# A change to a kernel

A Trainium2 kernel in raw Bass. Each change is traced through the code before it is run; then its result is given, and at the end why.

## The inputs

From the reference program:

~~~python
D_MODEL = 1024
BATCH = 1
SEQ = 512
DEPTH = 1
GDN_HEADS = 8
GDN_DK = 128
GDN_DV = 128
GDN_CONV = 4
CHUNK = 64
SC_WIDTH = D_MODEL
SC_CONV = 3
D_FF_RAW = (8 * D_MODEL + 2) // 3
D_FF = (D_FF_RAW + 255) // 256 * 256
EPS = 1e-6
N_MOD = 6
QK_W = GDN_HEADS * GDN_DK
V_W = GDN_HEADS * GDN_DV
QKV_W = 2 * QK_W + V_W
Q_OFF = 0
K_OFF = Q_OFF + QK_W
V_OFF = K_OFF + QK_W
Z_OFF = V_OFF + V_W
A_OFF = Z_OFF + V_W
BETA_OFF = A_OFF + GDN_HEADS
SCB_OFF = BETA_OFF + GDN_HEADS
SCC_OFF = SCB_OFF + SC_WIDTH
SCX_OFF = SCC_OFF + SC_WIDTH
GA_OFF = SCX_OFF + SC_WIDTH
GB_OFF = GA_OFF + D_MODEL
IN_COLS = GB_OFF + D_MODEL
DEPTH_2 = 2
N_MIXERS = 4
NORM_EPS = 1e-6
ROPE_THETA = 10000.0
HEAD_DIM = 64
NEG_INF = -1e30
POOL_WINDOWS = (2, 4, 8, 16)
POOL_GROUP = D_MODEL // len(POOL_WINDOWS)
DIFF_HEADS = D_MODEL // (2 * HEAD_DIM)
DIFF_SUBLN_EPS = 1e-5
Q_BLOCK = 128
LRU_WIDTH = D_MODEL
LRU_BLOCKS = D_MODEL // HEAD_DIM
LRU_BLOCK_DIM = LRU_WIDTH // LRU_BLOCKS
LRU_CONV = 4
def setup_inputs(seed=0):
    out = dict(first_inputs(seed))
    for name, value in second_inputs(seed + 1).items():
        if name != "x":
            out[name + "_2"] = value
    return out
def setup_inputs(seed=0):
    import zlib
    import numpy as np
    out = dict(_drawn_inputs(seed))
    spreads = {}
    factors = {'norm1_w': 6.455,
     'gdn_norm_w': 64.0,
     'norm2_w': 64.0,
     'diff_lam_q1_2': 4.619,
     'diff_lam_k1_2': 3.298,
     'diff_lam_k2_2': 2.911,
     'ffn_conv_b_2': 4.737,
     'gdn_a_log': 3.138}
    for name, (base, spread) in spreads.items():
        noise = np.random.default_rng([zlib.crc32(name.encode()), seed]).standard_normal(out[name].shape)
        drawn = base * np.exp(spread * noise) if base else spread * noise
        out[name] = jnp.asarray(drawn.astype(out[name].dtype))
    for name, factor in factors.items():
        out[name] = (out[name] * factor).astype(out[name].dtype)
    return out
~~~

## The kernel

This version passes the check below. Parts that the changes do not touch are left out, as marked.

~~~python
from contextlib import ExitStack
import numpy as np
import concourse.bass as bass
from concourse import mybir
F32, F32R, I32 = mybir.dt.float32, mybir.dt.float32r, mybir.dt.int32
ALU = mybir.AluOpType
ACT = mybir.ActivationFunctionType
AX_X = mybir.AxisListType.X
MULT, ADD, SUB = ALU.mult, ALU.add, ALU.subtract
P = 128
T = 512
D = 1024
KD = D // P
NC = T // P
H = 8
FF = 2816
KF = FF // P
UPS = KF // 2
# ... lines 19 to 21 left out
LEVELS = 6
EPS = 1e-6
# ... lines 24 to 33 left out
V_FCW = (256, 384)
# ... lines 35 to 37 left out
C_FREQ, C_SIGN, C_MEAN, C_INVD, C_ZERO = C_COL, C_COL + 1, C_COL + 2, C_COL + 3, C_COL + 4
TWO_PI = (6.28125, 0.0019350051879882812, 3.0199157663e-07)
FORBIDDEN = -1e4
MAGIC = 12582912.0
S_HALF, S_GNW, S_PI2, S_SUB, S_LAM = 0, 1, 2, 3, 4
S_DT = 5
S_MS, S_RSTD, S_KSQ, S_KSS, S_KN = 8, 12, 16, 20, 24
# ... lines 45 to 50 stand in the diff
    s, c = np.arange(P)[:, None], np.arange(P)[None, :]
    tile = np.zeros((P, C_COL + 8), np.float32)
    tile[:, C_ID:C_ID + P] = s == c
    tile[:, C_ONE:C_ONE + P] = 1.0
    tile[:, C_UP:C_UP + P] = c >= s
# ... lines 56 to 60 left out
    tile[:, C_MEAN] = 1.0 / P
    tile[:, C_INVD] = 1.0 / D
    masks = np.zeros((P, LEVELS, P), np.float32)
    for n in range(LEVELS):
# ... lines 65 to 80 left out
    def __init__(self, n0, step=0, i=0):
        self.n0, self.step, self.i = n0, step, i
        self.slot, self.raw = n0 % RING, n0 % 2
        self.before = n0 + step * i
# ... lines 85 to 99 left out
class Stream:
    def __init__(self):
        self.tiles, self.outs = 0, [0] * 8
    def stage(self, tiles, banks, times=1):
        s = Stage(self.tiles, tiles, tuple(self.outs), tuple(banks), times)
        self.tiles += tiles * times
# ... lines 106 to 135 stand in the diff
for _n in range(NC):
    ATT_DVE += [f"max{_n + 1}", f"neg{_n + 1}"] if _n + 1 < NC else []
    ATT_DVE += ["v_lo"] if _n == 1 else []
    ATT_DVE += [f"recip{_n}", f"lam{_n}", f"second{_n}", f"a{_n}"]
    ATT_DVE += [f"turn_lo{_n - 2}"] if _n >= 2 else []
ATT_DVE += ["turn_lo2", "turn_lo3", "mean", "scale", "lo"]
ATT_FILL = {"scores1": 1, "scores2": 1, "scores3": 1, "turn0": 1, "turn1": 1, "turn2": 1, "turn3": 1, "pv": 2, "sums": 1, "rows": 2}
ATT_LAST = {"scores1": 6, "scores2": 6, "scores3": 6, "turn0": 6, "turn1": 6, "turn2": 5, "turn3": 5, "pv": 6, "sums": 5, "rows": 5}
assert sum(ATT_FILL.values()) == 12 and sum(ATT_LAST.values()) == KD * (H - 1)
def ahead_of_heads(steps):
    return 4 if steps is DVE_STEPS else 1
def step(steps, name, h):
    return len(steps) * h + (ahead_of_heads(steps) + 1 + steps.index(name))
def heads(steps, h):
    return len(steps) * h + ahead_of_heads(steps)
def last_head(name, h):
    return heads(DVE_STEPS, h) - len(DVE_STEPS[DVE_STEPS.index(name) + 1:])
def block_kernel(nc, a, out):
# ... lines 154 to 178 left out
    SCALED_NORMS = (N_MIX, N_FFN, N_OUT1)
    LATE_NORMS = (N_FFN0, N_ATT, N_FFN1)
    def split_base(r):
        return KD * SPLIT_NORMS.index(r)
# ... lines 183 to 188 stand in the diff
        place = [(nc.sbuf_base + 63) // 64 * 64]
        def sb(name, shape, dt=F32, at=None):
            size = int(np.prod(shape[1:])) * 4
            off = place[0] if at is None else at
            if at is None:
                place[0] += size
            assert off + size <= nc.sbuf_usable_end, (name, off + size, nc.sbuf_usable_end)
            return nc.alloc_sbuf_tensor_at(name, list(shape), dt, offset=off)
# ... lines 197 to 202 left out
        h_lo = sb("h_lo", [P, KD, T], F32R)
        cst = sb("cst", [P, C_COL + 8])
        masks = sb("masks", [P, LEVELS, P])
        vec = sb("vec", [P, 4 * P])
        mod = sb("mod", [P, 64])
# ... lines 208 to 214 stand in the diff
        b_tok = sb("b_tok", [P, NC, 16])
        bh_tok = sb("bh_tok", [P, NC, 16])
        work = place[0] = (place[0] + 63) // 64 * 64
        sq_sum = sb("sq_sum", [P, T])
        sq_tmp = sb("sq_tmp", [P, T])
# ... lines 220 to 222 left out
        ident, ones = cst[:, C_ID:C_ID + P], cst[:, C_ONE:C_ONE + P]
        one_col = cst[:, C_ONE:C_ONE + 1]
        inv_d_col = cst[:, C_INVD:C_INVD + 1]
# ... lines 226 to 235 left out
        names = ["q_s", "k_s", "v_s", "z_g", "th", "cc", "dec", "low_d", "low", "qk_t", "q_g", "u_t", "x_t",
                 "y_t", "k_beg", "k_dec", "v_b", "q_sq", "dia"]
        gd = {n: sb("gd_" + n, [P, T], at=work + 2048 * j) for j, n in enumerate(names)}
        gd["cx"] = gd["th"]
        low_part = (gd["low_d"], gd["dia"])
        ada_w = sb("ada_w", [P, 2, KD // 2, P], at=work + 2048 * len(names))
        ada_s = sb("ada_s", [P, 6, P], at=work + 2048 * len(names) + 4096)
        assert work + 2048 * len(names) + 4096 + 3072 <= end - 65536
# ... lines 244 to 253 left out
        names = ["swap", "rot", "v_f", "o_s", "o_n", "o_sq"]
        at = {n: sb("at_" + n, [P, T], at=wide + 2048 * j) for j, n in enumerate(names)}
        at.update({n: sb("at_" + n, [P, T], at=wide + 4096 * KF + 2048 * j) for j, n in enumerate(("cos", "sin"))})
# ... lines 257 to 259 left out
        at.update({n: sb("at_" + n, [P, T], F32R, at=wide + 2048 * (6 + j)) for j, n in enumerate(split_names)})
# ... lines 261 to 263 left out
        at_lo = sb("a_t_lo", [P, NC, T], F32R, at=wide + 2048 * 22)
        ao_hi = sb("ao_hi", [P, H, T], F32R, at=wide + 2048 * 26)
        ao_lo = sb("ao_lo", [P, H, T], F32R, at=wide + 2048 * 34)
        lam_in = masks[0:1, 0:2].rearrange("o c (e d) -> o c e d", e=2)
        o_tok = sb("o_tok", [P, NC, D], at=h_hi_at)
        ps = ctx.enter_context(nc.psum_tensor("ps", [P, 8, T], F32))
        def bank(b):
            return ps[:, b, :]
        def part_z(v, p):
            return v[:, T * p:T * p + T]
        def chunks(v):
            return v.rearrange("p (n c) -> p n c", n=NC)
        def part(v, n):
            return v[:, P * n:P * n + P]
        def spread(col):
            return col.unsqueeze(2).to_broadcast([P, NC, P])
        def every(tile128):
            return tile128.unsqueeze(1).to_broadcast([P, NC, P])
        def col4(c):
            return small[:, c:c + NC]
        def dyn(buf, m):
            if isinstance(m, int):
                return buf[:, m]
            return buf[:, bass.ds(m, 1), :].rearrange("p o t -> p (o t)")
        def col(buf, c):
            return buf[:, c:c + 1] if isinstance(c, int) else buf[:, bass.ds(c, 1)]
        def head_cols(tok, c):
            if isinstance(c, int):
                return tok[:, :, c]
            return tok[:, :, bass.ds(c, 1)].rearrange("p n o -> p (n o)")
# ... lines 294 to 311 left out
        g_pe, g_dve, g_act, g_pool = sem("g_pe"), sem("g_dve"), sem("g_act"), sem("g_pool")
        cv_act, cv_dve, sc_dve = sem("cv_act"), sem("cv_dve"), sem("sc_dve")
# ... lines 314 to 432 left out
        def _(pool):
            minus_half = small[:, S_HALF:S_HALF + 1].to_broadcast([P, NC])
            done = {"own": 0, "sum": 0}
            def add_square(m):
                if m == 0:
                    nc.gpsimd.tensor_tensor(sq_sum[:], x[:, m], x[:, m], MULT).then_inc(sq_done, 1)
                else:
                    pool.wait_ge(sq_done, done["sum"])
                    nc.gpsimd.tensor_tensor(sq_tmp[:], x[:, m], x[:, m], MULT).then_inc(sq_own, 1)
                    done["own"] += 1
                    pool.wait_ge(sq_own, done["own"])
                    nc.gpsimd.tensor_tensor(sq_sum[:], sq_sum[:], sq_tmp[:], ADD).then_inc(sq_done, 1)
                done["sum"] += 1
            def factor(r):
                pool.wait_ge(n_dve, r + 1)
                nc.gpsimd.tensor_tensor(col4(S_RSTD), col4(S_MS), minus_half, ALU.pow).then_inc(n_pool, 1)
# ... lines 449 to 457 left out
            def ada_load(h, j, half):
                ks = slice(4 * half, 4 * half + 4)
                src = w_ada[:, ks, bass.ds(h * (4 * P) + (2 * D + j * P), P)] if j < 4 else \
                    w_ada_f[:, ks, bass.ds(h * (2 * P) + (j - 4) * P, P)]
                nc.gpsimd.dma_start(ada_w[:, half], src).then_inc(ada_land[half], 16)
            def head(h, more):
                own = [42 * h + 1]
                def add(dst, a, b, op=ADD):
                    nc.gpsimd.tensor_tensor(dst, a, b, op).then_inc(ada_own, 1)
                    own[0] += 1
                    pool.wait_ge(ada_own, own[0])
                def modulation(j, half):
# ... lines 470 to 473 left out
                    add(w[:, 0] if half else ada_s[:, j], w[:, 0], w[:, 1])
                    if half:
                        add(ada_s[:, j], ada_s[:, j], w[:, 0])
# ... lines 477 to 481 left out
                pool.wait_ge(g_dve, step(DVE_STEPS, "kss", h))
                nc.gpsimd.tensor_tensor(col4(S_KN), col4(S_KSS), minus_half, ALU.pow).then_inc(g_pool, 1)
                modulation(0, 1)
                pool.wait_ge(g_pe, heads(PE_STEPS, h))
                pool.wait_ge(g_dve, step(DVE_STEPS, "lower", h))
                for n in range(LEVELS):
                    if n >= 2:
                        pool.wait_ge(g_pe, step(PE_STEPS, f"y{n - 2}", h))
                    nc.gpsimd.tensor_tensor(chunks(low_part[n % 2][:]), chunks(gd["low"][:]), every(masks[:, n]), MULT)\
                      .then_inc(g_pool, 1)
                    if n >= 1:
                        modulation((n + 1) // 2, (n + 1) % 2)
                for n in range(LEVELS + 1, 12):
                    modulation(n // 2, n % 2)
# ... lines 496 to 501 stand in the diff
            pool.sem_inc(ada_own, 1)
            for half in range(2):
                ada_load(0, 0, half)
            with pool.Fori(0, H - 1) as h:
# ... lines 506 to 517 left out
            nc.gpsimd.tensor_tensor(col4(S_POOL), col4(S_MS), minus_half, ALU.pow).then_inc(pl_rstd, 1)
# ... lines 519 to 521 left out
            def att_head(h):
                pool.wait_ge(t_dve, step(ATT_DVE, "mean", h))
                nc.gpsimd.tensor_tensor(col4(S_ON), col4(S_OMS), minus_half, ALU.pow).then_inc(t_pool, 1)
# ... lines 525 to 530 left out
        def _(act):
# ... lines 532 to 543 left out
            def weighted(m):
                b, before = DOWN[0].out(m % 4, m // 4)
                act.wait_ge(out_used[b], before + 1)
                nc.scalar.activation(h_hi[:, m], x[:, m], ACT.Copy, scale=col(wsc[:, W_GAIN], m)).then_inc(pl_hi, 1)
                if m >= 3:
                    act.wait_ge(pl_scaled, m - 2)
                nc.scalar.activation(tmp[:, 2 + m % 2] if m else scaled_sq, x[:, m], ACT.Square,
                                     scale=col(wsc[:, 2], m)).then_inc(pl_sq, 1)
            def shifted(m):
                act.wait_ge(n_t, m + 1)
                nc.scalar.activation(x[:, m], tmp[:, 2 + m % 2], ACT.Identity, bias=col(mod, SHF + m)).then_inc(n_ht, 1)
# ... lines 555 to 558 left out
            def unnormed_hi(r, gain, m):
                nc.scalar.activation(h_hi[:, m], x[:, m], ACT.Copy, scale=col(vec, gain + m)).then_inc(n_hi, 1)
# ... lines 561 to 563 left out
            def square(r, m):
                if m >= 6:
                    act.wait_ge(fsq_add, (KD - 2) * DVE_SUMS.index(r) + 1)
                nc.scalar.activation(tmp[:, m % 6], x[:, m], ACT.Square).then_inc(fsq_act, 1)
            def square_last(stage):
                b, before = stage.out(3, 1)
                act.wait_ge(out_used[b], before + 1)
                nc.scalar.activation(tmp[:, 5], x[:, KD - 1], ACT.Square).then_inc(sq_last, 1)
            def final_weighted(m):
# ... lines 573 to 576 left out
                nc.scalar.activation(tmp[:, m % 4], x[:, m], ACT.Copy, scale=col(vec, V_FIN + m)).then_inc(fin_x, 1)
# ... lines 578 to 581 left out
            def second_half():
                act.wait_ge(fin_pe, KD)
                act.wait_ge(n_pool, N_OUT2 + 1)
                for n in range(NC):
                    nc.scalar.activation(o_tok[:, n, T:2 * T], bank(3 + n), ACT.Copy, scale=small[:, S_RSTD + n:S_RSTD + n + 1])\
                      .then_inc(fin_act, 1)
            act.dma_start(cst[:], a["const_tile"]).then_inc(cst_in, 16)
# ... lines 589 to 594 left out
            nc.scalar.activation(cact[:, 0], vec[:, V_C:V_C + KD], ACT.Tanh, scale=0.5).then_inc(pro_act, 1)
# ... lines 596 to 600 left out
            for n in range(NC):
                squares = nc.scalar.activation(o_tok[:, n], x_tok[:, n], ACT.Square,
                                               accum_out=small[:, S_SQX + n:S_SQX + n + 1])
# ... lines 604 to 607 left out
            shifted_hi(N_MIX, lambda m: col(mod, SH1 + m))
# ... lines 609 to 614 left out
            nc.scalar.activation(ab[1][:], ab[1][:], ACT.Exp, scale=-1.0).then_inc(ab_act, 1)
            act.wait_ge(ab_in, 32)
            nc.scalar.activation(alog[:], alog[:], ACT.Exp).then_inc(ab_act, 1)
            def conv_tap(stage, t, i, n, hh):
                b, before = stage.out(t, i)
                act.wait_ge(tile_done, stage.tile(t, i).before + 1)
                nc.scalar.activation(conv_bufs[n][:], bank(b), ACT.Copy, scale=col(vec, hh + (V_CONV + 72 + 8 * n)))\
                  .then_inc(cv_act, 1)
            def conv_tanh(stage, t, i, n, hh):
                b, before = stage.out(t, i)
                act.wait_ge(out_used[b], before + 1)
                if not (isinstance(hh, int) and hh == 0 and n == 0):
                    act.wait_ge(cv_dve, 10 * hh + 3 * n)
                nc.scalar.activation(gd["th"][:], conv_bufs[n][:], ACT.Tanh, scale=0.5).then_inc(cv_act, 1)
            def z_tile(stage, t, i, hh):
                b, before = stage.out(t, i)
                act.wait_ge(tile_done, stage.tile(t, i).before + 1)
                nc.scalar.activation(gd["z_g"][:], bank(b), ACT.Copy, scale=small[:, S_GNW:S_GNW + 1]).then_inc(cv_act, 1)
                act.wait_ge(cv_dve, 10 * hh + 9)
                nc.scalar.activation(gd["th"][:], bank(b), ACT.Tanh, scale=0.5).then_inc(out_used[b], 1)
            conv_bufs = [gd[n] for n in ("q_s", "k_s", "v_s")]
            act.wait_ge(ab_dve, AB_LINKS)
            act.sem_inc(g_act, 1)
# ... lines 638 to 643 left out
            def second_gate(m):
# ... lines 645 to 647 left out
                nc.scalar.activation(gb_t[:, m], bank(b), ACT.Tanh, scale=0.5).then_inc(out_used[b], 1)
            def head(stage, i, h):
# ... lines 650 to 652 left out
                def after_pe(name):
                    act.wait_ge(g_pe, step(PE_STEPS, name, h))
                def after_dve(name):
                    act.wait_ge(g_dve, step(DVE_STEPS, name, h))
                def first_gate():
                    b, before = next_tile(stage, 3, i)
                    nc.scalar.activation(dyn(ga_t, h), bank(b), ACT.Tanh, scale=0.5).then_inc(out_used[b], 1)
                after_pe("kv_tokens")
                for n in range(NC):
                    k_sq = nc.scalar.activation(part(gd["y_t"], n), part(bank(2), n), ACT.Square,
                                                accum_out=small[:, S_KSQ + n:S_KSQ + n + 1])
                k_sq.then_inc(g_act, 1)
                after_dve("decay_arg")
                nc.scalar.activation(gd["dec"][:], gd["dec"][:], ACT.Exp).then_inc(g_act, 1)
                nc.scalar.activation(col4(S_EG), head_cols(g_tok, h), ACT.Exp).then_inc(g_act, 1)
                after_dve("g_left")
# ... lines 669 to 686 stand in the diff
                    if more and n == 1:
                        conv_tanh(stage, 1, i, 0, h + 1)
                        conv_tap(stage, 2, i, 1, h + 1)
                        ahead(2)
                    if more and n == 2:
# ... lines 692 to 697 left out
                    if more and n == LEVELS - 1:
# ... lines 699 to 704 left out
                        second_gate(n - 4)
                after_pe("w")
                nc.scalar.activation(gd["x_t"][:], bank(7), ACT.Copy).then_inc(g_act, 1)
                if more:
                    ahead(5)
# ... lines 710 to 717 stand in the diff
                    act.wait_ge(tile_done, stage.tile(6, i).before + 1)
# ... lines 719 to 729 stand in the diff
                    second_gate(5)
            with act.Fori(0, H - 1) as h:
                head(HEAD, h, h)
            head(LAST, 0, H - 1)
            act.wait_ge(out_used[LAST.out(2, 0)[0]], LAST.out(2, 0)[1] + 1)
            act.wait_ge(g_dve, heads(DVE_STEPS, H))
# ... lines 736 to 748 left out
            def rope_tables():
# ... lines 750 to 753 left out
                nc.scalar.activation(at["cos"][:], tmp[:, 1], ACT.Sin, bias=small[:, S_PI2:S_PI2 + 1], scale=-1.0)\
                  .then_inc(rp_act, 1)
            def feed_forward(f):
                base = 0 if f == 0 else 2 * UPS + 4 * UPS * (f - 1)
                own = 4 * UPS * (f - 1)
                with act.Fori(0, UPS) as i:
                    for j in range(2):
                        if f == 0:
                            b, before = next_tile(UP[f], 2 * j, i)
                            nc.scalar.activation(tmp[:, j], bank(b), ACT.Tanh, scale=0.5).then_inc(f_act, 1)
                        else:
# ... lines 765 to 767 left out
                            nc.scalar.activation(tmp[:, 2 + j], tmp[:, j], ACT.Identity,
                                                 bias=col(vec, 2 * i + (V_FCB + KF * (f - 1) + j)),
                                                 scale=col(vec, 2 * i + (V_FCW[f - 1] + KF + j))).then_inc(f_act, 1)
                            act.wait_ge(f_dve, 4 * i + (own + 2 * j + 2))
# ... lines 772 to 799 left out
            shifted_hi(N_FFN, lambda m: col(mod, SH2 + m))
# ... lines 801 to 808 left out
            for n in (2, 3):
                nc.scalar.activation(bands[:, n], bands[:, n], ACT.Copy, scale=small[:, S_POOL + n:S_POOL + n + 1])\
# ... lines 811 to 836 left out
            def att_head(stage, h, nxt):
                after = stage.tile0 + 3
                def after_pe(name):
                    act.wait_ge(t_pe, step(ATT_PE, name, h))
                def exp(q):
# ... lines 842 to 844 left out
                    for c in range(2):
                        s = 2 * (q % 2) + c
                        e = nc.scalar.activation(prob[:, q % 2, c], bank(2 + s), ACT.Exp, bias=small[:, S_NEG + s:S_NEG + s + 1],
                                                 scale=0.125, accum_out=small[:, S_SUM + s:S_SUM + s + 1])
                    e.then_inc(t_act, 1)
                def turned(q):
                    after_pe(f"turn{q}")
                    nc.scalar.activation(at_hi[:, :, P * q:P * q + P], chunks(bank(6 + q % 2)), ACT.Copy).then_inc(t_act, 1)
# ... lines 853 to 875 left out
                nc.scalar.activation(at["o_s"][:], bank(7), ACT.Copy, scale=small[:, S_SUB:S_SUB + 1]).then_inc(t_act, 1)
                nc.scalar.activation(at["o_sq"][:], bank(7), ACT.Square).then_inc(t_act, 1)
# ... lines 878 to 885 left out
                act.wait_ge(t_dve, step(ATT_DVE, "scale", h))
# ... lines 887 to 907 left out
        def _(dve):
# ... lines 909 to 945 left out
            def mean_squares(r):
                dve.wait_ge(n_pe, 2 * r + 1)
                nc.vector.tensor_scalar(col4(S_MS), bank(2)[:, 0:NC], EPS, None, ADD).then_inc(n_dve, 1)
# ... lines 949 to 954 left out
            def normed_shift(r, scale, shift, late=None):
# ... lines 956 to 960 left out
                for m in range(KD):
                    if m >= 4:
                        dve.wait_ge(h_ready, split_base(r) + m - 3)
                    nc.vector.scalar_tensor_tensor(tmp[:, 2 + m % 4], x[:, m], scale(m), bank(3), MULT, MULT).then_inc(n_ht, 1)
# ... lines 965 to 992 left out
            for k in range(KD):
# ... lines 994 to 1000 left out
                if k == 3:
                    dve.wait_ge(x_sq, 1)
                    nc.vector.tensor_scalar(col4(S_MS), col4(S_SQX), 1.0 / D, EPS, MULT, ADD).then_inc(n_dve, 1)
            dve.wait_ge(pro_pe, 10)
            nc.vector.tensor_tensor(mod[:, 0:16], bank(1)[:, 0:16], vec[:, V_BADA:V_BADA + 16], ADD).then_inc(pro_dve, 1)
# ... lines 1006 to 1050 left out
            nc.vector.tensor_copy(col4(S_G), head_cols(g_tok, 0)).then_inc(g_dve, 1)
            dve.wait_ge(g_dve, 1)
            dve.sem_inc(g_dve, ahead_of_heads(DVE_STEPS) - 1)
            def conv_taps(stage, t, i, n, hh):
# ... lines 1055 to 1057 left out
                for d in (1, 2, 3):
                    if d > 1:
                        dve.wait_ge(cv_dve, 10 * hh + 3 * n + d - 1)
                    nc.vector.scalar_tensor_tensor(buf[:, d:T], bank(b)[:, 0:T - d],
                                                   col(vec, hh + (V_CONV + 24 * (3 - d) + 8 * n)), buf[:, d:T], MULT, ADD)\
                      .then_inc(*((cv_dve, 1) if d < 3 else (out_used[b], 1)))
            def conv_silu(n, hh):
                dve.wait_ge(cv_act, 7 * hh + 2 * n + 2)
                nc.vector.scalar_tensor_tensor(conv_bufs[n][:], gd["th"][:], 1.0, conv_bufs[n][:], ADD, MULT).then_inc(cv_dve, 1)
            def z_silu(stage, t, i, hh):
# ... lines 1068 to 1070 left out
                nc.vector.scalar_tensor_tensor(gd["z_g"][:], gd["th"][:], 1.0, gd["z_g"][:], ADD, MULT).then_inc(cv_dve, 1)
            conv_bufs = [gd[n] for n in ("q_s", "k_s", "v_s")]
# ... lines 1073 to 1078 left out
            def head(stage, i, h):
# ... lines 1080 to 1083 left out
                def short_conv():
                    b0, before0 = stage.out(0, i)
                    b, before = stage.out(scx, i)
                    dve.wait_ge(cv_dve, 10 * h + (19 if more else 10))
# ... lines 1088 to 1103 left out
                def after_pe(name):
                    dve.wait_ge(g_pe, step(PE_STEPS, name, h))
                def after_act(name):
                    dve.wait_ge(g_act, step(ACT_STEPS, name, h))
                def own(name):
                    dve.wait_ge(g_dve, step(DVE_STEPS, name, h))
                g_col = head_cols(g_tok, h)
                after_act("k_squares")
                nc.vector.tensor_scalar(col4(S_KSS), col4(S_KSQ), 4 * EPS, None, ADD).then_inc(g_dve, 1)
                after_pe("g_rows")
                for n in range(NC):
                    arg = nc.vector.scalar_tensor_tensor(part(gd["dec"], n), part(bank(4), n), col(g_tok[:, n], h),
                                                         cst[:, C_LOW:C_LOW + P], SUB, ALU.min)
                arg.then_inc(g_dve, 1)
                nc.vector.tensor_tensor(col4(S_LEFT), chunks(bank(4))[:, :, P - 1], g_col, SUB).then_inc(g_dve, 1)
                dve.wait_ge(g_pool, step(POOL_STEPS, "k_norm", h))
                nc.vector.scalar_tensor_tensor(col4(S_KB), col4(S_KN), -1.0, head_cols(b_tok, h + H), MULT, MULT)\
                  .then_inc(g_dve, 1)
                after_act("exp_decay")
                after_pe("kb_rows")
                nc.vector.tensor_tensor(gd["low_d"][:], gd["dec"][:], bank(7), MULT).then_inc(g_dve, 1)
                own("kb_decay")
                for n in range(NC):
                    low = nc.vector.scalar_tensor_tensor(part(gd["low"], n), part(bank(5), n), small[:, S_KN + n:S_KN + n + 1],
                                                         part(gd["low_d"], n), MULT, MULT)
                low.then_inc(g_dve, 1)
                own("lower")
                nc.vector.tensor_tensor(chunks(gd["u_t"][:]), chunks(gd["low"][:]), every(cst[:, C_L1:C_L1 + P]), MULT)\
                  .then_inc(g_dve, 1)
                own("u_pairs")
                nc.vector.tensor_tensor(chunks(gd["u_t"][:]), chunks(gd["u_t"][:]), every(ident), ADD).then_inc(g_dve, 1)
                after_act("exp_g_rows")
                nc.vector.tensor_tensor(gd["q_g"][:], gd["q_s"][:], gd["y_t"][:], MULT).then_inc(g_dve, 1)
                for n in range(NC):
                    qk = nc.vector.scalar_tensor_tensor(part(gd["qk_t"], n), part(bank(6), n), small[:, S_KN + n:S_KN + n + 1],
                                                        part(gd["dec"], n), MULT, MULT)
                qk.then_inc(g_dve, 1)
                ahead(0)
                for n in range(LEVELS):
                    after_pe(f"y{n}")
# ... lines 1144 to 1149 stand in the diff
                        nc.vector.tensor_tensor(chunks(gd["v_b"][:]), chunks(bank(3)), spread(head_cols(bh_tok, h + H)), MULT)\
                          .then_inc(g_dve, 1)
                        own("kbeg_scale")
                        nc.vector.tensor_tensor(chunks(gd["k_beg"][:]), chunks(bank(2)), spread(col4(S_KBEG)), MULT)\
                          .then_inc(g_dve, 1)
# ... lines 1155 to 1164 left out
                    if not more and n == LEVELS - 1:
                        ahead(4)
                    if n == LEVELS - 1:
                        break
                    after_pe(f"x{n}")
                    nc.vector.tensor_copy(gd["x_t"][:], bank(5)).then_inc(g_dve, 1)
                    if n == 0:
                        after_act("exp_left")
                        for c in range(NC):
                            k_dec = nc.vector.scalar_tensor_tensor(part(gd["k_dec"], c), part(bank(2), c), small[:, S_KN + c:S_KN + c + 1],
# ... lines 1175 to 1193 left out
                for n in range(NC):
                    after_pe(f"v_new{n}")
                    nc.vector.tensor_copy(part(gd["y_t"], n), part(bank(2), n)).then_inc(g_dve, 1)
                    if more and n == 0:
                        ahead(4)
                    if n < NC - 1:
                        after_pe(f"o{n}")
                        if n == 0:
                            nc.vector.tensor_copy(state[:], part(bank(4), 0)).then_inc(g_dve, 1)
                        else:
                            nc.vector.scalar_tensor_tensor(state[:], state[:], small[:, S_ELAST + n:S_ELAST + n + 1],
                                                           part(bank(4), 0), MULT, ADD).then_inc(g_dve, 1)
                    if more and n == 1:
                        short_gate()
                        ahead(5)
# ... lines 1209 to 1229 stand in the diff
                    ahead(7)
                    z_silu(stage, 7, i, h + 1)
                else:
                    ahead(8)
                    ahead(9)
# ... lines 1235 to 1237 left out
            dve.wait_ge(g_dve, heads(DVE_STEPS, H))
            nc.vector.scalar_tensor_tensor(wsc[:, 1], mod[:, SC2:SC2 + KD], 1.0, vec[:, V_N2:V_N2 + KD], ADD, MULT)
            nc.vector.scalar_tensor_tensor(wsc[:, 2], mod[:, SCF:SCF + KD], 1.0, vec[:, V_NF:V_NF + KD], ADD, MULT)
            nc.vector.tensor_scalar(mod[:, G1:G1 + KD], mod[:, G1:G1 + KD], 0.5, None, MULT).then_inc(mod_ready, 1)
            dve.wait_ge(mod_ready, 2)
            shift = mod[:, SHF:SHF + KD]
# ... lines 1244 to 1248 left out
            nc.vector.tensor_reduce(small[:, S_SHSQ:S_SHSQ + 1], wsc[:, W_SQ], AX_X, ADD)
# ... lines 1250 to 1271 left out
            for n in range(KD):
# ... lines 1273 to 1277 left out
                nc.vector.scalar_tensor_tensor(x[:, n], bank(b), col(mod, G1 + n), x[:, n], MULT, ADD).then_inc(out_used[b], 1)
                if n < KD - 1:
                    split(tile.ahead())
            def rope_tables():
                ang, rnd = tmp[:, 0], tmp[:, 1]
                dve.wait_ge(rp_pe, 1)
                nc.vector.tensor_scalar(ang, bank(4), cst[:, C_FREQ:C_FREQ + 1], None, MULT).then_inc(rp_dve, 1)
# ... lines 1285 to 1294 left out
                nc.vector.tensor_scalar(at["sin"][:], at["sin"][:], cst[:, C_SIGN:C_SIGN + 1], None, MULT).then_inc(rp_dve, 1)
            def feed_forward(f):
                base = 0 if f == 0 else 2 * UPS + 4 * UPS * (f - 1)
                own = 4 * UPS * (f - 1)
                with dve.Fori(0, UPS) as i:
                    for j in range(2):
# ... lines 1301 to 1305 left out
                        else:
# ... lines 1307 to 1315 left out
                            dve.wait_ge(f_dve, 4 * i + (own + 2 * j + 1))
# ... lines 1317 to 1400 left out
            own = [0]
            def link(ins):
                ins.then_inc(pl_own, 1)
                own[0] += 1
                dve.wait_ge(pl_own, own[0])
# ... lines 1406 to 1410 left out
            nc.vector.tensor_scalar(ms, ms, 0.0, EPS, ALU.max, ADD).then_inc(pl_mean, 1)
# ... lines 1412 to 1439 left out
            nc.vector.tensor_reduce(small[0:1, S_MAX:S_MAX + 2], lam_in[:, :, 0], AX_X, ADD).then_inc(rp_dve, 1)
# ... lines 1441 to 1470 left out
            def att_head(stage, h, nxt):
# ... lines 1472 to 1478 left out
                def own(name):
                    dve.wait_ge(t_dve, step(ATT_DVE, name, h))
# ... lines 1481 to 1488 left out
                def turn_lo(q):
                    dve.wait_ge(t_act, step(ATT_ACT, f"turn{q}", h))
# ... lines 1491 to 1493 left out
                for q in range(NC):
# ... lines 1495 to 1508 left out
                    if q >= 2:
                        dve.wait_ge(t_pe, step(ATT_PE, f"turn{q - 2}", h))
# ... lines 1511 to 1535 left out
                nc.vector.tensor_scalar(col4(S_OMS), bank(7)[:, 0:NC], SUBLN_EPS, None, ADD).then_inc(t_dve, 1)
# ... lines 1537 to 1573 left out
        def _(pe):
# ... lines 1575 to 1599 left out
            def turn(dst, src, n_rows=P):
                return nc.tensor.transpose(dst, src, ident[0:n_rows, 0:n_rows])
# ... lines 1602 to 1622 left out
            def rows_of(b, c):
                for n in range(NC):
                    t = turn(part(bank(b), n), small[:, c + n:c + n + 1].to_broadcast([P, P]))
                return t
            def sums(r, between=None):
# ... lines 1628 to 1631 left out
                for n in range(NC):
                    nc.tensor.matmul(bank(2)[:, n:n + 1], part(sq_sum, n), inv_d_col, start=n == 0, stop=False, skip_group_check=True)
# ... lines 1634 to 1640 left out
                for n in range(NC):
                    s = nc.tensor.matmul(bank(2)[:, n:n + 1], part(last_sq, n), inv_d_col, start=False, stop=True, skip_group_check=True)
# ... lines 1643 to 1646 left out
            def rows(r):
                pe.wait_ge(n_pool, r + 1)
                rows_of(3, S_RSTD).then_inc(n_pe, 1)
# ... lines 1650 to 1653 left out
            for n, rows_in in enumerate(PACK_ROWS):
                t = turn(bank(KD - 1)[:, P * n:P * n + rows_in], pack[0:rows_in, n, :], rows_in)
            t.then_inc(pro_pe, 1)
            pe.wait_ge(x_in, 16)
            for m in range(KD):
                if m == KD - 1:
                    pe.wait_ge(pro_dve, 3)
                for n in range(NC):
                    t = turn(part(bank(m), n), x_tok[:, n, P * m:P * m + P])
# ... lines 1663 to 1675 left out
            for j in range(4, 16):
                nc.tensor.matmul(bank(1)[:, j:j + 1], ada0_sum[:, P * j:P * j + P], one_col, start=True, stop=True)
# ... lines 1678 to 1684 left out
            for n in range(NC):
                t = turn(bank(2)[:, 2 * H * n:2 * H * n + 2 * H], part(ab_f[0:2 * H], n), 2 * H)
# ... lines 1687 to 1689 left out
            nc.tensor.matmul(bank(3)[:, 0:2 * H * NC], cst[:, C_UP:C_UP + P], ab[6][:].rearrange("p n c -> p (n c)"),
                             start=True, stop=True).then_inc(ab_pe, 1)
            pe.sem_inc(g_pe, 1)
            for t in range(2, 4):
                product(QKVZ, t, 0, h_hi, h_lo)
            def head(stage, i, h, fills):
                q_s, k_s, v_s, x_t, y_t, u_t = [gd[n] for n in ("q_s", "k_s", "v_s", "x_t", "y_t", "u_t")]
                filled = [0]
                def fill(name):
                    for _ in range(fills.get(name, 0)):
                        t, q = divmod(filled[0], 4)
                        quarter(stage, t, t, i, q)
                        filled[0] += 1
                def after_dve(name):
                    pe.wait_ge(g_dve, step(DVE_STEPS, name, h))
                def after_act(name):
                    pe.wait_ge(g_act, step(ACT_STEPS, name, h))
                def by_chunk(b, lhs, rhs, turned=False):
                    for n in range(NC):
                        if turned:
                            ins = turn(part(bank(b), n), part(lhs, n))
                        else:
                            ins = nc.tensor.matmul(part(bank(b), n), part(lhs, n), part(rhs, n), start=True, stop=True)
# ... lines 1713 to 1726 stand in the diff
                after_dve("kb")
                rows_of(7, S_KB).then_inc(g_pe, 1)
                fill("x_pairs")
# ... lines 1730 to 1735 stand in the diff
                    if n:
                        after_dve(f"x{n - 1}")
                    else:
                        after_act("x_pairs")
                    by_chunk(4, low_part[n % 2], x_t).then_inc(g_pe, 1)
                    fill(f"x{n}")
                    if n == LEVELS - 1:
                        fill(f"u{n}")
                    after_dve(f"y{n}")
                    if n:
                        after_act(f"u{n - 1}")
                    if n < LEVELS - 1:
                        by_chunk(5, u_t, y_t).then_inc(g_pe, 1)
                    by_chunk(6, y_t, u_t).then_inc(g_pe, 1)
                fill("w")
                after_act(f"u{LEVELS - 1}")
                by_chunk(7, gd["k_beg"], u_t).then_inc(g_pe, 1)
                for n in range(NC):
                    fill(f"v_new{n}")
                    v_new = nc.tensor.matmul(part(bank(2), n), part(u_t, n), part(gd["v_b"], n), start=True, stop=n == 0)
                    if n:
                        after_act("w")
                        after_dve(f"state{n - 1}")
                        v_new = nc.tensor.matmul(part(bank(2), n), part(x_t, n), state[:], start=False, stop=True)
                    v_new.then_inc(g_pe, 1)
# ... lines 1761 to 1782 stand in the diff
            head(LAST, 0, H - 1, LAST_FILL)
            pe.wait_ge(sc_split, 2)
            pe.wait_ge(g_dve, heads(DVE_STEPS, H))
            with pe.Fori(0, 2) as i:
                for m in range(4):
# ... lines 1788 to 1819 left out
            def final_turn(m):
# ... lines 1821 to 1823 left out
                for n in range(NC):
                    t = turn(part(bank(3 + n), m % 4), part(tmp[:, m % 4], n))
# ... lines 1826 to 1850 left out
            def z_piece(n, p):
# ... lines 1852 to 1858 left out
                for g in (0, 1):
                    for k in (0, 1):
                        c = 4 * p + 2 * g + k
                        dst = bank(Z_BANK[n, p])[:, 2 * P * g:2 * P * g + 2 * P]
                        last = z_term(dst, tile, g, k, part(h_hi[:, c], n), part(h_lo[:, c], n))
# ... lines 1864 to 1868 left out
            rows_of(3, S_RSTD).then_inc(n_pe, 1)
# ... lines 1870 to 1919 left out
            def att_head(stage, h, nxt):
                filled = [0]
                def fill(name):
                    for _ in range((ATT_FILL if nxt else ATT_LAST).get(name, 0)):
                        if nxt:
                            t, q = divmod(filled[0], 4)
                            quarter(stage, t, t, 0, q)
                        else:
                            projection(*divmod(filled[0], H - 1))
                        filled[0] += 1
# ... lines 1930 to 1960 left out
                    s = nc.tensor.matmul(bank(7)[:, n:n + 1], part(at["o_sq"], n), cst[:, C_MEAN:C_MEAN + 1], start=True, stop=True)
# ... lines 1962 to 1964 left out
                rows_of(6, S_ON).then_inc(t_pe, 1)
# ... lines 1966 to 1984 left out
    arrays.update(const_tile=tile, const_masks=masks, const_bands=bands)
# ... lines 1986 to 1991 left out
~~~

## The check

Each version is built for the chip and then run in the instruction-level simulator with its race detector on. The run must end, and the outputs must be finite and agree with the reference within bounds. A version can fail by a data race, a semaphore race, a deadlock, NaN or inf, wrong values, a read of memory that it has not written, or a refusal by the build. The simulator fills memory that was never written with NaN and refuses most reads of bytes that still belong to an earlier tile.

## Change 1, to the kernel above

~~~diff
--- before.py
+++ after.py
@@ -45,6 +45,7 @@
 S_EG, S_ELAST, S_ELEFT, S_LEFT, S_OMS, S_ON = 28, 32, 36, 40, 44, 48
 S_KB, S_KBEG, S_KDEC, S_G = 52, 56, 60, 64
 S_POOL, S_SHSQ, S_SQX = 68, 72, 73
+S_OSQ, S_QSQ, S_ADA = 80, 84, 88
 S_MAX, S_NEG, S_SUM, S_REC, S_L = 16, 20, 24, 28, 32
 W_GAIN, W_CROSS, W_SHIFT, W_SQ = 3, 4, 5, 6
 def constants():
@@ -106,30 +107,30 @@
         for b in range(8):
             self.outs[b] += s.banks.count(b) * times
         return s
-PE_STEPS = ["kv_tokens", "g_rows", "kk_qk", "kb_rows", "x_pairs"]
+PE_STEPS = ["kv_tokens", "g_rows", "kk_qk", "kb_rows", "x_pairs", "q_tokens"]
 DVE_STEPS = ["kss", "decay_arg", "g_left", "kb", "kb_decay", "lower", "u_pairs", "u0", "q_g", "qk"]
-ACT_STEPS = ["k_squares", "exp_decay", "exp_g", "exp_g_rows", "exp_last", "exp_left", "q_squares", "x_pairs"]
+ACT_STEPS = ["k_squares", "exp_decay", "exp_g", "exp_g_rows", "exp_last", "exp_left", "x_pairs", "q_squares"]
 POOL_STEPS = ["k_norm"] + [f"mask{_n}" for _n in range(LEVELS)] + ["ada", "o_norm"]
 for _n in range(LEVELS):
     _x = [f"x{_n}"] if _n < LEVELS - 1 else []
     PE_STEPS += [f"y{_n}"] + _x + [f"u{_n}"]
     ACT_STEPS += [f"u{_n}"]
-    DVE_STEPS += [f"y{_n}"] + (["kbeg_scale", "v_beta", "k_beg"] if _n == 0 else []) + _x
+    DVE_STEPS += [f"y{_n}"] + (["kbeg_scale", "v_beta", "k_beg"] if _n == 0 else ["q_sum"] if _n == 1 else []) + _x
     DVE_STEPS += ["k_dec"] if _n == 0 else []
 PE_STEPS += ["w"]
 ACT_STEPS += ["w", "o_squares", "o_hi"]
 for _n in range(NC):
     PE_STEPS += [f"v_new{_n}", f"o{_n}"]
     DVE_STEPS += [f"v_new{_n}"] + ([f"state{_n}"] if _n < NC - 1 else [])
-PE_STEPS += ["o_sums", "o_norm_rows"]
-DVE_STEPS += ["o_sum", "o_mean", "ada", "ada_f", "o_gate", "g_col", "o_scale", "o_lo"]
-HEAD_FILL = {name: 1 for name in PE_STEPS if name not in [f"u{_n}" for _n in range(LEVELS - 1)]}
-HEAD_FILL.update(kb_rows=2, x_pairs=3, o_sums=2)
-LAST_FILL = dict(HEAD_FILL, y1=2, y2=2, y3=2, y4=2, y5=2, v_new0=2, o_sums=3)
+PE_STEPS += ["ada_turns", "o_turn"]
+DVE_STEPS += ["o_mean", "ada_sum", "ada_f_sum", "ada", "ada_f", "o_scale", "g_col", "o_gate", "o_lo"]
+HEAD_FILL = {name: 1 for name in PE_STEPS if name not in ["q_tokens"] + [f"u{_n}" for _n in range(LEVELS - 1)]}
+HEAD_FILL.update(kb_rows=2, x_pairs=4)
+LAST_FILL = dict(HEAD_FILL, y1=2, y2=2, y3=2, y4=2, y5=2, v_new0=2, ada_turns=2)
 LAST_FILL["w"] = LAST_FILL["u5"] = 1
-LAST_FILL["o_norm_rows"] = 40 - (sum(LAST_FILL.values()) - LAST_FILL["o_norm_rows"])
+LAST_FILL["o_turn"] = 40 - (sum(LAST_FILL.values()) - LAST_FILL["o_turn"])
 LAST_FILL["tail"] = 8
-assert sum(HEAD_FILL.values()) == 32 and sum(LAST_FILL.values()) == 48 and LAST_FILL["o_norm_rows"] in (1, 2)
+assert sum(HEAD_FILL.values()) == 32 and sum(LAST_FILL.values()) == 48 and LAST_FILL["o_turn"] in (1, 2)
 ATT_PE = ["scores0", "scores1", "v_turn", "scores2", "scores3"] + [f"turn{_q}" for _q in range(NC)] + ["pv", "sums", "rows"]
 ATT_ACT = ["exp0", "exp1", "v_hi", "exp2", "turn0", "exp3", "turn1", "turn2", "turn3", "o", "squares", "hi"]
 ATT_DVE = ["max0", "neg0"]
@@ -183,6 +184,7 @@
     def scaled_base(r):
         return KD * SCALED_NORMS.index(r)
     AB_LINKS = 26
+    O_BANK = (3, 5, 6, 7)
     Z_BANK = {(0, 0): 4, (1, 0): 7, (2, 0): 5, (3, 0): 6, (0, 1): 0, (1, 1): 1, (2, 1): 4, (3, 1): 7}
     ctx = ExitStack()
     with ctx:
@@ -208,7 +210,7 @@
         wsc = sb("wsc", [P, 7, KD])
         shg = sb("shg", [P, 2, KD], F32R)
         cact = sb("cact", [P, 2, KD])
-        small = sb("small", [P, 80])
+        small = sb("small", [P, 96])
         alog = sb("alog", [P, H])
         state = sb("state", [P, P])
         g_tok = sb("g_tok", [P, NC, 16])
@@ -496,6 +498,7 @@
                 pool.sem_inc(g_pool, 1)
                 pool.wait_ge(g_dve, step(DVE_STEPS, "o_mean", h))
                 nc.gpsimd.tensor_tensor(col4(S_ON), col4(S_OMS), minus_half, ALU.pow).then_inc(g_pool, 1)
+                pool.wait_ge(g_pe, step(PE_STEPS, "ada_turns", h))
             pool.wait_ge(masks_in, 16)
             pool.wait_ge(ab_dve, AB_LINKS)
             pool.sem_inc(g_pool, 1)
@@ -669,18 +672,21 @@
                 nc.scalar.activation(gd["y_t"][:], bank(4), ACT.Exp).then_inc(g_act, 1)
                 nc.scalar.activation(col4(S_ELAST), chunks(bank(4))[:, :, P - 1], ACT.Exp).then_inc(g_act, 1)
                 nc.scalar.activation(col4(S_ELEFT), col4(S_LEFT), ACT.Exp).then_inc(g_act, 1)
-                nc.scalar.activation(gd["q_sq"][:], gd["q_s"][:], ACT.Square, scale=P * 1e-3).then_inc(g_act, 1)
                 ahead(0)
                 b, before = stage.out(0, i)
                 act.wait_ge(tile_done, stage.tile(0, i).before + 1)
                 nc.scalar.activation(gd["cc"][:], bank(b), ACT.Copy).then_inc(out_used[b], 1)
                 after_pe("x_pairs")
                 nc.scalar.activation(gd["x_t"][:], bank(4), ACT.Copy).then_inc(g_act, 1)
+                after_pe("q_tokens")
+                for n in range(NC):
+                    q_sq = nc.scalar.activation(part(gd["q_sq"], n), part(bank(7), n), ACT.Square, scale=(P * EPS) ** 0.5,
+                                                accum_out=small[:, S_QSQ + n:S_QSQ + n + 1])
+                q_sq.then_inc(g_act, 1)
                 for n in range(LEVELS):
                     after_pe(f"u{n}")
                     nc.scalar.activation(gd["u_t"][:], bank(6), ACT.Copy).then_inc(g_act, 1)
                     if more and n == 0:
-                        after_pe("kk_qk")
                         after_dve("q_g")
                         conv_tap(stage, 1, i, 0, h + 1)
                         ahead(1)
@@ -710,8 +716,11 @@
                 else:
                     second_gate(2)
                     second_gate(3)
-                after_pe(f"o{NC - 1}")
-                nc.scalar.activation(gd["dec"][:], bank(3), ACT.Square).then_inc(g_act, 1)
+                for n in range(NC):
+                    after_pe(f"o{n}")
+                    o_sq = nc.scalar.activation(part(gd["dec"], n), part(bank(O_BANK[n]), 0), ACT.Square,
+                                                accum_out=small[:, S_OSQ + n:S_OSQ + n + 1])
+                o_sq.then_inc(g_act, 1)
                 if more:
                     ahead(6)
                     b, before = stage.out(6, i)
@@ -719,11 +728,10 @@
                     nc.scalar.activation(dyn(ga_t, h), bank(b), ACT.Tanh, scale=0.5).then_inc(out_used[b], 1)
                 else:
                     second_gate(4)
-                after_dve("o_scale")
+                after_dve("o_gate")
                 nc.scalar.activation(dyn(og_hi, h), gd["low_d"][:], ACT.Copy).then_inc(g_act, 1)
                 if more:
                     ahead(7)
-                    after_dve("o_gate")
                     act.wait_ge(sc_dve, 3 * h + 3)
                     z_tile(stage, 7, i, h + 1)
                 else:
@@ -1144,6 +1152,9 @@
                     if n == 0:
                         own("q_g")
                     nc.vector.tensor_tensor(chunks(gd["y_t"][:]), chunks(bank(4)), every(ident), ADD).then_inc(g_dve, 1)
+                    if n == 1:
+                        after_act("q_squares")
+                        nc.vector.tensor_scalar(col4(S_QSQ), col4(S_QSQ), P * EPS * 4 * EPS, None, ADD).then_inc(g_dve, 1)
                     if n == 0:
                         after_act("exp_g")
                         nc.vector.tensor_tensor(col4(S_KBEG), col4(S_KB), col4(S_EG), MULT).then_inc(g_dve, 1)
@@ -1209,21 +1220,26 @@
                     if not more and n < 3:
                         ahead(5 + n)
                 after_act("o_squares")
-                nc.vector.tensor_tensor(gd["dec"][:], gd["dec"][:], gd["q_sq"][:], ADD).then_inc(g_dve, 1)
-                after_pe("o_sums")
-                nc.vector.tensor_scalar(col4(S_OMS), bank(5)[:, 0:NC], P * EPS * 4 * EPS, None, ADD).then_inc(g_dve, 1)
-                nc.vector.tensor_tensor(mod[:, bass.ds(4 * h + 16, 4)], bank(5)[:, 8:12],
+                nc.vector.scalar_tensor_tensor(col4(S_OMS), col4(S_OSQ), 1.0 / P, col4(S_QSQ), MULT, ADD).then_inc(g_dve, 1)
+                after_pe("ada_turns")
+                nc.vector.tensor_reduce(small[:, S_ADA:S_ADA + 4], chunks(bank(2)), AX_X, ADD).then_inc(g_dve, 1)
+                nc.vector.tensor_reduce(small[:, S_ADA + 4:S_ADA + 6], chunks(bank(4))[:, 0:2], AX_X, ADD).then_inc(g_dve, 1)
+                own("ada_sum")
+                nc.vector.tensor_tensor(mod[:, bass.ds(4 * h + 16, 4)], small[:, S_ADA:S_ADA + 4],
                                         vec[:, bass.ds(4 * h + (V_BADA + 16), 4)], ADD).then_inc(g_dve, 1)
-                nc.vector.tensor_tensor(mod[:, bass.ds(2 * h + 48, 2)], bank(5)[:, 12:14],
+                own("ada_f_sum")
+                nc.vector.tensor_tensor(mod[:, bass.ds(2 * h + 48, 2)], small[:, S_ADA + 4:S_ADA + 6],
                                         vec[:, bass.ds(2 * h + V_BADAF, 2)], ADD).then_inc(g_dve, 1)
-                dve.wait_ge(cv_dve, 10 * h + 10)
-                nc.vector.tensor_tensor(gd["low"][:], bank(3), gd["z_g"][:], MULT).then_inc(g_dve, 1)
+                dve.wait_ge(g_pool, step(POOL_STEPS, "o_norm", h))
+                nc.vector.tensor_scalar(part(gd["low"], 0), part(bank(O_BANK[0]), 0), small[:, S_ON:S_ON + 1], None, MULT)
+                nc.vector.tensor_tensor(chunks(gd["low"][:])[:, 1:NC], ps[:, O_BANK[1]:O_BANK[1] + NC - 1, 0:P],
+                                        spread(col4(S_ON))[:, 1:NC], MULT).then_inc(g_dve, 1)
                 nc.vector.tensor_copy(col4(S_G), head_cols(g_tok, h + 1 if more else h)).then_inc(g_dve, 1)
                 if more:
                     ahead(6)
-                after_pe("o_norm_rows")
-                own("o_gate")
-                nc.vector.tensor_tensor(gd["low_d"][:], gd["low"][:], bank(6), MULT).then_inc(g_dve, 1)
+                dve.wait_ge(cv_dve, 10 * h + 10)
+                after_pe("o_turn")
+                nc.vector.tensor_tensor(gd["low_d"][:], bank(6), gd["z_g"][:], MULT).then_inc(g_dve, 1)
                 after_act("o_hi")
                 nc.vector.tensor_tensor(dyn(og_lo, h), gd["low_d"][:], dyn(og_hi, h).bitcast(F32), SUB).then_inc(g_dve, 1)
                 if more:
@@ -1713,14 +1729,14 @@
                     return ins
                 fill("kv_tokens")
                 pe.wait_ge(cv_dve, 10 * h + 9)
-                pe.wait_ge(g_dve, last_head("o_gate", h))
+                pe.wait_ge(g_dve, last_head("o_scale", h))
                 by_chunk(2, k_s, None, True)
                 by_chunk(3, v_s, None, True).then_inc(g_pe, 1)
                 fill("g_rows")
                 pe.wait_ge(g_dve, last_head("g_col", h))
                 rows_of(4, S_G).then_inc(g_pe, 1)
                 fill("kk_qk")
-                pe.wait_ge(g_dve, last_head("o_scale", h))
+                pe.wait_ge(g_dve, last_head("o_gate", h))
                 by_chunk(5, k_s, k_s)
                 by_chunk(6, k_s, q_s).then_inc(g_pe, 1)
                 fill("kb_rows")
@@ -1730,6 +1746,7 @@
                 after_dve("u0")
                 after_act("exp_last")
                 by_chunk(4, u_t, None, True).then_inc(g_pe, 1)
+                by_chunk(7, q_s, None, True).then_inc(g_pe, 1)
                 for n in range(LEVELS):
                     fill(f"y{n}")
                     pe.wait_ge(g_pool, step(POOL_STEPS, f"mask{n}", h))
@@ -1761,22 +1778,19 @@
                     fill(f"o{n}")
                     after_dve(f"v_new{n}")
                     if n:
-                        nc.tensor.matmul(part(bank(3), n), state[:], part(gd["q_g"], n), start=True, stop=False)
-                    o = nc.tensor.matmul(part(bank(3), n), part(y_t, n), part(gd["qk_t"], n), start=n == 0, stop=True)
+                        nc.tensor.matmul(part(bank(O_BANK[n]), 0), part(gd["q_g"], n), state[:], start=True, stop=False)
+                    o = nc.tensor.matmul(part(bank(O_BANK[n]), 0), part(gd["qk_t"], n), part(y_t, n), start=n == 0, stop=True)
                     if n < NC - 1:
                         o = nc.tensor.matmul(part(bank(4), 0), part(gd["k_dec"], n), part(y_t, n), start=True, stop=True)
                     o.then_inc(g_pe, 1)
-                fill("o_sums")
-                after_dve("o_sum")
-                for n in range(NC):
-                    nc.tensor.matmul(bank(5)[:, n:n + 1], part(gd["dec"], n), cst[:, C_MEAN:C_MEAN + 1], start=True, stop=True)
+                fill("ada_turns")
                 pe.wait_ge(g_pool, step(POOL_STEPS, "ada", h))
                 for j in range(6):
-                    s = nc.tensor.matmul(bank(5)[:, 8 + j:9 + j], ada_s[:, j], one_col, start=True, stop=True)
-                s.then_inc(g_pe, 1)
-                fill("o_norm_rows")
-                pe.wait_ge(g_pool, step(POOL_STEPS, "o_norm", h))
-                rows_of(6, S_ON).then_inc(g_pe, 1)
+                    t = turn(part(bank(2 if j < 4 else 4), j % 4), ada_s[:, j])
+                t.then_inc(g_pe, 1)
+                fill("o_turn")
+                after_dve("o_scale")
+                by_chunk(6, gd["low"], None, True).then_inc(g_pe, 1)
                 fill("tail")
             with pe.Fori(0, H - 1) as h:
                 head(HEAD, h, h, HEAD_FILL)
~~~

### Trace

1. The hunks in order.
   - Constants: S_OSQ, S_QSQ and S_ADA at columns 80, 84 and 88.
   - Step lists and fills: PE gains q_tokens, ada_turns and o_turn; ACT reorders q_squares; DVE gains q_sum, ada_sum and ada_f_sum and loses o_sum.
   - O_BANK = (3, 5, 6, 7). `small` grows from 80 to 96 columns.
   - Pool: a wait on ada_turns at the end of each head.
   - ACT: q squares read bank 7 with accum_out; o squares run per chunk; waits change for q_s, o_hi and z_g.
   - DVE: q_sum at n == 1, then a new tail (mean, reductions over banks 2 and 4, scale, gate).
   - PE: last_head names, q transposes into bank 7, o product operands swapped, ada transposes into banks 2 and 4, `low` transposed into bank 6.

2. Step counts.
   - PE increments run x_pairs, q_tokens, the levels, w, v_new/o, `t.then_inc` (ada_turns), `by_chunk(6, ...)` (o_turn). This is the list order.
   - ACT gives exp_left, x_pairs, q_squares, u0. The list agrees.
   - DVE gives y1, q_sum, x1. Its tail gives o_mean, ada_sum, ada_f_sum, ada, ada_f, o_scale, g_col, o_gate, o_lo; the first o_scale instruction has no increment. That also matches.
   - For h = 0, `last_head("o_scale")` = 4-3 = 1, g_col 2, o_gate 3, all supplied by the initial copy and `sem_inc(..., 3)`.

3. Fill sums.
   - PE_STEPS has 6+17+1+8+2 = 34 names. Minus q_tokens and u0..u4 leaves 28; kb_rows=2 and x_pairs=4 bring it to 32.
   - LAST: 32+5+1+1 = 39, so o_turn = 40-38 = 2, and the tail of 8 makes 48. The asserts hold.

4. Does the earlier fill make a cycle? Fills from x_pairs to o3 run one quarter ahead.
   - In HEAD, quarter 8 (tile 2, q 0) now stands before the x_pairs product. If tile 2 reuses tile 0's bank, its release is ACT's `gd["cc"]` copy, placed before `after_pe("x_pairs")`.
   - In LAST the running totals are 9 after x_pairs, then y1 13, x1 14, y2 16, x2 17, y3 19, x3 20, y4 22, x4 23, y5 25. Quarter 24 (tile 6) thus moves from u5 to y5, ahead of the y5 product, while DVE's LAST `ahead(4)` follows `after_pe("y5")`.
   - Does `ahead(4)` prepare tile 6? The old totals were y5 24, u5 25, w 26, v_new0 28, o0 29, so tile 7 began inside fill o0, before o0's increment. DVE's `ahead(5)` comes after `after_pe("o0")`. Had `ahead(k)` prepared tile k+2, the passing kernel would have stopped there. The lead is therefore at least three.
   - With a lead of three, tile 7 (now in v_new0) needs `ahead(4)`, at y5; tile 8 (v_new2) needs `ahead(5)`, after o0; tile 9 (ada_turns) needs `ahead(6)`. All come earlier.
   - In HEAD, tile 3 starts in fill x1 and tile 4 in x3. The DVE taps that release them are left out, so this remains open rather than proven.

5. q path.
   - Bank 7 held the kb rows, read by kb_decay. PE passes `after_dve("u0")`, later than kb_decay, before `by_chunk(7, q_s, None, True)`.
   - ACT waits q_tokens before reading. The w product overwrites bank 7 after `after_act(f"u{LEVELS - 1}")`, later than q_squares.
   - q_s is overwritten by conv_tap. ACT has waited q_tokens, which follows kk_qk on the in-order PE, and it waits q_g for the DVE reader. The removed kk_qk wait is covered.
   - Value: the old form was mean of (P·1e-3·q)² = P·1e-6·Σq². The new form is Σ(P·EPS·q²). Equal.

6. S_QSQ.
   - ACT writes four accumulators and DVE waits q_squares before q_sum.
   - o_mean reads it on the same engine much later. The Trainium skill's Vector page warns that the DRAIN alone does not protect such a read. Here PE waits x1 (after q_sum) before the y2 product and DVE waits y2, so a semaphore chain orders it.
   - The next head's ACT rewrite follows `after_dve("decay_arg")`.

7. o products.
   - `lhsT.T @ rhs` with q_g and state gives [token, dv]; qk_t with y_t gives the same shape. For n ≥ 1 the first has start=True and the second start=False, both in one bank, so the sum accumulates.
   - The Trainium skill's PSUM page says first_mm clears a whole bank's bits; each O_BANK holds one group, so none is disturbed.
   - Earlier readers: bank 3 was read by v_beta, bank 5 by x4, bank 6 by ACT u5, bank 7 by ACT w. PE has passed y5, u5 and `after_act("w")` (at n = 1) before o1, o2, o3; v_beta precedes y5.
   - Does ACT read a bank under a PE write? It reads O_BANK[n] after o{n}, while PE is on a different O_BANK, 2 or 4. The fill banks are left out, but banks 3, 5, 6 and 7 also carried head products before.

8. Normalisation.
   - accum_out per chunk gives Σo² per token; times 1/P plus S_QSQ equals the old mean. S_ON comes from Pool and is waited for.
   - The o_scale slice `ps[:, 5:8, 0:P]` matches banks 5, 6, 7 and S_ON[1:4], shape [P, 3, P]. One input is PSUM and one SBUF, which is legal.
   - PE turns `low` after o_scale. Bank 6's o2 has been read by then by both ACT and DVE. DVE gates with z_g after o_turn, in [dv, token] layout, where the per-partition weight in z_g belongs.
   - `low` is next written at "lower", after DVE itself waited o_turn.

9. ada path.
   - Before the turns, PE has waited v_new3 (bank 2 drained) and state2 (bank 4 drained). j = 0..3 fill bank 2, and j = 4, 5 fill chunks 0 and 1 of bank 4; the reductions take exactly those.
   - Each reduction over the free axis equals the old column sum. `own` waits cover S_ADA, whose columns 88..93 lie inside 96.
   - Pool rewrites ada_s only after its new ada_turns wait. PE needs Pool's "ada", incremented earlier, so no cycle.

10. Next head's banks.
   - Banks 2 and 3 wait o_scale (after ada_sum), bank 4 waits g_col (after ada_f_sum), bank 5 and bank 6 wait o_gate, and bank 7 follows.
   - ACT's z_g rewrite comes after its o_gate wait, now before o_hi. low_d is read after o_gate. `dec` is rewritten by DVE after o_squares.
   - The moved `cv_dve` wait is 10h+10, counted by DVE's own increments, so it still covers z_silu.

11. Weighing. No printed line breaks an order, a value or an operand rule. The riskiest new access is o_scale's read of banks 3, 5, 6 and 7 against PE's reuse, closed by `after_dve("o_scale")` and `last_head("o_scale", h)`. The remaining risk is a deadlock from the shifted fills, whose release lines are left out. A pass is expected.

Verdict before the run: it passes the check (chance of passing: 73 in 100).

### Result

The version passed the check. It also gave the right result on a Trainium2 chip.

## Why change 1 passed

A near version failed with a data race:

~~~text
PsumBankConflict: PSUM bank conflict (core 0): PE WRITE(ps) and the earlier Activation READ(ps) both use PSUM bank 3, partitions 0-31, and nothing orders them: the earlier instruction is Activation instruction #85 and engine PE is only synchronized with Activation instructions through #83.
Prior Instruction I-1788 : ACT Activation wait:S[g_pe]>=R[Activation_tmp_1785] out=[dt.float32@gd_dec_93_set:[[512, 128], [1, 128]], dt.float32@small_62_set+80:[[96, 128], [1, 1]]] in=[dt.float32@ps_set+1536:[[4096, 128], [1, 128]], 0, 1, 0] func=ActivationFunctionType.Square 
[cut]
~~~

From that version to this one (the hunks that bear on the fault; 5 others are left out):

~~~diff
--- before.py
+++ after.py
@@ -185,4 +185,5 @@
         return KD * SCALED_NORMS.index(r)
     AB_LINKS = 26
+    O_BANK = (3, 5, 6, 7)
     Z_BANK = {(0, 0): 4, (1, 0): 7, (2, 0): 5, (3, 0): 6, (0, 1): 0, (1, 1): 1, (2, 1): 4, (3, 1): 7}
     ctx = ExitStack()
@@ -718,5 +719,5 @@
                 for n in range(NC):
                     after_pe(f"o{n}")
-                    o_sq = nc.scalar.activation(part(gd["dec"], n), part(bank(3), n), ACT.Square,
+                    o_sq = nc.scalar.activation(part(gd["dec"], n), part(bank(O_BANK[n]), 0), ACT.Square,
                                                 accum_out=small[:, S_OSQ + n:S_OSQ + n + 1])
                 o_sq.then_inc(g_act, 1)
@@ -1774,6 +1779,6 @@
                     after_dve(f"v_new{n}")
                     if n:
-                        nc.tensor.matmul(part(bank(3), n), part(gd["q_g"], n), state[:], start=True, stop=False)
-                    o = nc.tensor.matmul(part(bank(3), n), part(gd["qk_t"], n), part(y_t, n), start=n == 0, stop=True)
+                        nc.tensor.matmul(part(bank(O_BANK[n]), 0), part(gd["q_g"], n), state[:], start=True, stop=False)
+                    o = nc.tensor.matmul(part(bank(O_BANK[n]), 0), part(gd["qk_t"], n), part(y_t, n), start=n == 0, stop=True)
                     if n < NC - 1:
                         o = nc.tensor.matmul(part(bank(4), 0), part(gd["k_dec"], n), part(y_t, n), start=True, stop=True)
~~~

The likeliest break is the overlap of ACT and PE in the output loop. ACT squares chunk n as soon as `after_pe(f"o{n}")` passes, while PE goes on to chunk n+1 with no wait on those squares.

The deciding rule is on the PSUM skill page and in the message: two engines must not use one bank in the same 32-partition quadrant at once, even at disjoint columns.

The near version put every chunk in bank 3, as `part(bank(3), n)`. The earlier read in its message is at `ps_set+1536`, and 1536 = 3 x 512, so bank 3, first chunk. It accumulates at `small_62_set+80`, which is `S_OSQ` with n = 0. The PE write is cut from the message; likely it is chunk 1's product. PE was synchronized with ACT only through #83, and the read was #85.

Here `O_BANK = (3, 5, 6, 7)` gives each chunk its own bank: while ACT reads `part(bank(O_BANK[n]), 0)`, PE writes another entry, bank 2 or bank 4. Apart from the fills, whose banks are left out, PE first returns to one of these banks with the `low` transposes into bank 6, after `after_dve("o_scale")`. DVE reaches that step only after `after_act("o_squares")`. In the kernel before the change, ACT waited for `o{NC - 1}` before reading bank 3, so no chunk was still being written.

The trace in hindsight. The forecast was right. Step 7 decided it: it asked whether ACT reads a bank under a PE write and found PE "on a different O_BANK, 2 or 4"; step 8 closed the later reuse of bank 6.

The recounts hold: 34 PE names, 28 with fills, 32 in HEAD, 39 and then 40 in LAST with `o_turn` = 2, and the running totals 9 to 25.

Step 4 left HEAD's tiles 3 and 4 open, and its lead of three for LAST is inferred from left-out code. Step 7 guessed the fill banks. The simulator run settles those doubts for the check, and the chip run gave the right result. Step 11 ranked the `o_scale` read as riskiest, though the near version broke at ACT's squares.

To carry over. When a reader is changed to start per chunk instead of after the last chunk, check that the producer's next chunk goes to another PSUM bank or waits for the reader, since separate columns of one bank still collide in the same quadrant.
